# A change to a kernel

A Trainium2 kernel in Tile for eight cores. Each change is traced through the code before it is run; then its result is given, and at the end why.

## The inputs

From the reference program:

~~~python
D_MODEL = 1024
BATCH = 1
SEQ = 256
DEPTH = 2
N_MIXERS = 4
D_FF = 2816
N_MOD = 9
EPS = 1e-6
Q_BLOCK = 128
GRID_W = 64
POOL_WINDOWS = (2, 4, 8, 16)
N_POOL = len(POOL_WINDOWS)
POOL_GROUP = D_MODEL // N_POOL
DIFF_HEADS = 8
DIFF_HEAD_DIM = D_MODEL // DIFF_HEADS // 2
DIFF_V_DIM = 2 * DIFF_HEAD_DIM
ROPE_THETA = 500000.0
ROT_DIM = DIFF_HEAD_DIM // 4
GQA_HEADS = 8
GQA_KV_HEADS = 2
GQA_HEAD_DIM = D_MODEL // GQA_HEADS
GQA_GROUP = GQA_HEADS // GQA_KV_HEADS
GQA_Q_DIM = GQA_HEADS * GQA_HEAD_DIM
GQA_KV_DIM = GQA_KV_HEADS * GQA_HEAD_DIM
AXIAL_THETA = 10000.0
AXIAL_DIM = GQA_HEAD_DIM // 2
CONV_WIDTH = 3
kernel_name = "hybrid_interleaved_adaln_encoder"
_drawn_inputs = setup_float32
def setup_float32(seed: int = 0) -> dict:
    key = jax.random.key(0)
    ks = jax.random.split(key, 24)
    def nrm(k, shape, scale):
        return jax.random.normal(k, shape, jnp.float32) * scale
    D = D_MODEL
    return {
        "x": nrm(ks[0], (BATCH, SEQ, D), 1.0),
        "c": nrm(ks[1], (BATCH, D), 1.0),
        "mod_w": nrm(ks[2], (DEPTH, D, N_MOD * D), 0.5 * D ** -0.5),
        "mod_b": nrm(ks[3], (DEPTH, N_MOD * D), 0.02),
        "norm_g": 1.0 + nrm(ks[4], (DEPTH, 3, D), 0.1),
        "ffn_w_gu": nrm(ks[5], (DEPTH, 2, D, 2 * D_FF), D ** -0.5),
        "ffn_w_down": nrm(ks[6], (DEPTH, 2, D_FF, D), D_FF ** -0.5),
        "pool_w": nrm(ks[7], (N_POOL, POOL_GROUP, POOL_GROUP), POOL_GROUP ** -0.5),
        "pool_scale": 1.0 + nrm(ks[8], (D,), 0.1),
        "diff_w_qkv": nrm(ks[9], (D, 3 * D), D ** -0.5),
        "diff_lambda": nrm(ks[10], (4, DIFF_HEAD_DIM), 0.1),
        "diff_subln_g": 1.0 + nrm(ks[11], (DIFF_V_DIM,), 0.1),
        "diff_w_o": nrm(ks[12], (D, D), D ** -0.5),
        "gqa_w_qkv": nrm(ks[13], (D, GQA_Q_DIM + 2 * GQA_KV_DIM), D ** -0.5),
        "gqa_q_norm_g": 1.0 + nrm(ks[14], (GQA_HEAD_DIM,), 0.1),
        "gqa_k_norm_g": 1.0 + nrm(ks[15], (GQA_HEAD_DIM,), 0.1),
        "gqa_w_o": nrm(ks[16], (D, D), D ** -0.5),
        "conv_w_in": nrm(ks[17], (D, 3 * D), D ** -0.5),
        "conv_w": nrm(ks[18], (CONV_WIDTH, D), CONV_WIDTH ** -0.5),
        "conv_w_out": nrm(ks[19], (D, D), D ** -0.5),
        "final_g": 1.0 + nrm(ks[20], (D,), 0.1),
    }
def setup_float32(seed=0):
    import zlib
    import numpy as np
    out = dict(_drawn_inputs(seed))
    spreads = {}
    factors = {'diff_lambda': 2.956, 'diff_subln_g': 2.836}
    for name, (base, spread) in spreads.items():
        noise = np.random.default_rng([zlib.crc32(name.encode()), seed]).standard_normal(out[name].shape)
        drawn = base * np.exp(spread * noise) if base else spread * noise
        out[name] = __import__('jax').numpy.asarray(drawn.astype(out[name].dtype))
    for name, factor in factors.items():
        out[name] = (out[name] * factor).astype(out[name].dtype)
    return out
def setup_inputs():
    return {k: jnp.asarray(v).astype(jnp.bfloat16) for k, v in setup_float32(0).items()}
~~~

## The kernel

This version passes the check below.

~~~python
import math
import ml_dtypes
import numpy as np
import concourse.bass as bass
from concourse import mybir
F32 = mybir.dt.float32
BF = mybir.dt.bfloat16
I32 = mybir.dt.int32
ACTF = mybir.ActivationFunctionType
OP = mybir.AluOpType
AX = mybir.AxisListType
CORES = ("core_a", "core_b", "hbm")
EPS = 1e-6
FF = 352
LAM_INIT = 0.8 - 0.6 * math.exp(-0.3)
def input_shard_spec():
    return {
        "c": (None, CORES),
        "mod_w": (None, CORES, None),
        "ffn_w_down": (None, None, CORES, None),
        "diff_w_o": (CORES, None),
    }
def _tables():
    ident = np.eye(128, dtype=np.float32)
    rot = np.zeros((128, 128), np.float32)
    for b in (0, 64):
        for d in range(8):
            rot[b + d, b + d + 8] = -1.0
            rot[b + d + 8, b + d] = 1.0
    cb = np.concatenate([ident, rot.T, np.full((128, 128), 1.0 / 1024, np.float32),
                         np.full((128, 128), 1.0 / 128, np.float32), np.zeros((128, 256), np.float32)], axis=1)
    left = np.float32(EPS)
    for k in range(3):
        part = np.float32(ml_dtypes.bfloat16(left))
        cb[k, 512:640] = part
        left = np.float32(left - part)
    cb[0:3, 640:768] = 1.0
    inv = 1.0 / (500000.0 ** (np.arange(0, 16, 2, dtype=np.float64) / 16))
    ang = np.arange(256)[None, :] * inv[:, None]
    cs = np.ones((128, 256), np.float32)
    sn = np.zeros((128, 256), np.float32)
    for b in (0, 64):
        for h in (0, 8):
            cs[b + h:b + h + 8] = np.cos(ang)
            sn[b + h:b + h + 8] = np.sin(ang)
    rope = np.concatenate([cs, sn], axis=1)
    pool = np.zeros((8, 2, 96), np.float32)
    for r in range(8):
        for s in range(2):
            t = 128 * s + 16 * r + np.arange(16)
            for g, w in enumerate((2, 4, 8, 16)):
                cnt = np.clip(t + w // 2, 0, 256) - np.clip(t - w // 2, 0, 256)
                pool[r, s, g * 16:(g + 1) * 16] = 1.0 / cnt
            tw = 128 * s + 16 * r - 8 + np.arange(32)
            pool[r, s, 64:96] = (tw >= 0) & (tw < 256)
    pool = np.repeat(pool.reshape(8, 1, 192), 128, axis=1).reshape(1024, 192)
    return cb.astype(ml_dtypes.bfloat16), rope, np.ascontiguousarray(pool)
def kernel(tc, ins, outs):
    E = mybir.EngineType
    with tc.manual_schedule(engines={E.PE, E.DVE, E.Activation, E.Pool, E.SP}):
        _body(tc, ins, outs)
def _body(tc, ins, outs):
    nc = tc.nc
    v, sc, pe, gp = nc.vector, nc.scalar, nc.tensor, nc.gpsimd
    G = [list(range(8))]
    cb_np, rope_np, pool_np = _tables()
    cb_d = nc.inline_tensor(cb_np, name="cb_tab")
    rope_d = nc.inline_tensor(rope_np, name="rope_tab")
    pool_d = nc.inline_tensor(pool_np, name="pool_tab")
    with (
        tc.sbuf_pool(name="wt", bufs=1) as W,
        tc.sbuf_pool(name="wk", bufs=2) as K,
        tc.psum_pool(name="ps", bufs=3) as PS,
    ):
        def wt(shape, dt, name, tag=None):
            return W.tile(shape, dt, name=name, tag=tag or name)
        def ps_gu(shape=(128, 512), dt=F32):
            return PS.tile(list(shape), dt, name="gu", tag="gu", bufs=3)
        def ps_y(shape=(128, 512), dt=F32):
            return PS.tile(list(shape), dt, name="yp", tag="yp", bufs=3)
        def ps_r(shape=(128, 512), dt=F32):
            return PS.tile(list(shape), dt, name="rd", tag="rd", bufs=2)
        x_sb = wt([128, 2, 1024], BF, "x_sb", "wg11")
        xn = wt([128, 2, 1024], BF, "xn", "wu11")
        xTp = wt([128, 8, 272], BF, "xTp", "wd11")
        h0 = wt([128, 8, 272], BF, "h0", "wqkv")
        c_sb = wt([128, 1], BF, "c_sb")
        lamb = wt([128, 256], BF, "lamb")
        cb = wt([128, 768], BF, "cb")
        tr1 = wt([128, 128], BF, "tr1")
        tr2 = wt([128, 128], BF, "tr2")
        poolt = wt([128, 192], F32, "poolt")
        subg = wt([128, 1], BF, "subg")
        MP = ((0, 16), (16, 32), (48, 24))
        modw = [[None] * 3, [None] * 3]
        wg = [[None, None], [None, None]]
        wu = [[None, None], [None, None]]
        wd = [[None, None], [None, None]]
        late = {}
        def q_mod(l, i):
            b, n = MP[i]
            modw[l][i] = t = wt([128, n * 128], BF, f"modw{l}{i}", f"modw{i}")
            h = n * 64 if n > 16 else n * 128
            for k in range(0, n * 128, h):
                yield h * 128 * 2 / 3.3e5, t[:, k:k + h], ins["mod_w"][l][:, b * 128 + k:b * 128 + k + h]
        def q_gu(l, j, which):
            src = ins["ffn_w_gu"][l][j].rearrange("(c p) f -> p c f", p=128)
            t = (wg, wu)[which]
            t[l][j] = wt([128, 8, FF], BF, f"w{which}{l}{j}", f"w{'gu'[which]}{l}{j}")
            for k in range(0, 8, 4):
                yield 1.1, t[l][j][:, k:k + 4, :], src[:, k:k + 4, bass.ds(pid_s * FF + 2816 * which, FF)]
        def q_d(l, j):
            src = ins["ffn_w_down"][l][j]
            t = wd[l][j] = wt([128, 3, 1024], BF, f"wd{l}{j}")
            yield 1.56, t[:, 0:2, :], src[0:256, :].rearrange("(a p) d -> p a d", p=128)
            yield 0.6, t[0:96, 2, :], src[256:352, :]
        def q_small():
            yield 0.1, tr2[0:72, :], ins["mod_b"][1].rearrange("(b p) -> b p", p=128)
            yield 0.05, tr2[72:80, :], ins["pool_scale"].rearrange("(c p) -> c p", p=128)
            yield 0.05, tr2[80:88, :], ins["final_g"].rearrange("(c p) -> c p", p=128)
            yield 0.3, poolt[:], pool_d[bass.ds(pid_s * 128, 128), :]
            yield 0.2, lamb[:], ins["diff_lambda"].rearrange("a d -> (a d)").partition_broadcast(128)
            yield 0.1, subg[:], ins["diff_subln_g"].rearrange("(p a) -> p a", a=1)
        def q_pool():
            late["pw"] = t = wt([128, 8, 256], BF, "pw")
            yield 1.6, t[:], ins["pool_w"].rearrange("g (k p) e -> p (g k) e", p=128)
        def q_qkv():
            qsrc = ins["diff_w_qkv"].rearrange("(c p) f -> p c f", p=128)
            late["wqkv"] = t = wt([128, 8, 3, 128], BF, "wqkv")
            for i in range(3):
                yield 1.46, t[:, :, i, :], qsrc[:, :, bass.ds(pid_s * 128 + 1024 * i, 128)]
        def q_att():
            late["rope"] = t = wt([128, 512], F32, "rope")
            yield 0.8, t[:], rope_d[:, :]
            late["wo"] = t = wt([128, 1024], BF, "wo")
            yield 0.8, t[:], ins["diff_w_o"][:, :]
        def stream(*gens):
            for key, g in gens:
                for item in g:
                    yield key, item
                done.add(key)
        done = set()
        def pull(gen, budget=1e9, until=None, gate=None):
            while budget > 0 and (until is None or until not in done):
                got = next(gen, None)
                if got is None:
                    break
                _, (cost, o, i) = got
                ld = nc.sync.dma_start(out=o, in_=i)
                budget -= cost
                if gate is not None:
                    tc.add_manual_dep(ld.ins, gate.ins.name,
                                      mybir.DependencyInfo(mybir.DependencyClass.Sync, mybir.DependencyReason.DATA),
                                      reason="the send goes first")
        junk = wt([128, 2], F32, "junk")
        gp.memset(junk[:], 0.0)
        nc.sync.dma_start(out=x_sb[:, 0, :], in_=ins["x"][0][0:128, :])
        sc.dma_start(out=c_sb[:], in_=ins["c"].rearrange("a p -> p a"))
        nc.sync.dma_start(out=x_sb[:, 1, :], in_=ins["x"][0][128:256, :])
        sc.activation(out=junk[:], in_=junk[:], func=ACTF.Silu)
        pull(stream((None, q_mod(0, 0))))
        nc.sync.dma_start(out=cb[:], in_=cb_d[:, :])
        nc.sync.dma_start(out=tr1[0:72, :], in_=ins["mod_b"][0].rearrange("(b p) -> b p", p=128))
        nc.sync.dma_start(out=tr1[72:120, :], in_=ins["norm_g"].rearrange("l n (c p) -> (l n c) p", p=128))
        pid_s = nc.sync.partition_id()
        pid_v = nc.vector.partition_id()
        pull(stream((None, q_gu(0, 0, 1))))
        rest = stream(("gu00", q_gu(0, 0, 0)), ("m01", q_mod(0, 1)), ("wd00", q_d(0, 0)), ("m02", q_mod(0, 2)),
                      ("small", q_small()),
                      ("pw", q_pool()), ("gu01", q_gu(0, 1, 0)), ("gu01", q_gu(0, 1, 1)), ("wd01", q_d(0, 1)),
                      ("m10", q_mod(1, 0)), ("gu10", q_gu(1, 0, 0)), ("gu10", q_gu(1, 0, 1)), ("m11", q_mod(1, 1)),
                      ("wd10", q_d(1, 0)), ("m12", q_mod(1, 2)),
                      ("qkv", q_qkv()), ("att", q_att()), ("gu11", q_gu(1, 1, 0)), ("gu11", q_gu(1, 1, 1)),
                      ("wd11", q_d(1, 1)), ("end", iter(())))
        ident = cb[:, 0:128]
        rotT = cb[:, 128:256]
        ones_d = cb[:, 256:384]
        ones_e = cb[:, 384:512]
        eps3 = cb[0:3, 512:640]
        one3 = cb[0:3, 640:768]
        m_in = [[wt([128, n], F32, f"m_in{l}{i}") for i, (_, n) in enumerate(MP)] for l in range(2)]
        m_out = [[wt([128, 8, n], F32, f"m_out{l}{i}") for i, (_, n) in enumerate(MP)] for l in range(2)]
        rs_w = [32, 16, 16, 16, 16]
        rs_out = [[wt([128, 8, 8, rs_w[i]], BF, f"rs{i}{s}") for s in range(2)] for i in range(5)]
        ag_out = [[wt([128, 8, 8, 16], BF, f"ag{i}{s}") for s in range(2)] for i in range(4)]
        fin_out = [wt([128, 1024], BF, f"fo{s}") for s in range(2)]
        shared = [t[:] for t in fin_out] + [t[:] for a in rs_out + ag_out + m_out for t in a]
        nsem = len(shared)
        with tc.collective(replica_groups=G, shared_outs=shared, sems=nsem) as cc:
            sems = list(cc.sems)
            def send(out, src, last, budget=0.0, until=None, **kw):
                s = sems.pop(0)
                inc = cc.remote_dma_broadcast_einops(out, src, remote_sem=s, **kw)
                pull(rest, budget, until, gate=last)
                cc.wait_inc(s, inc, acquire=[out])
            def gather(out, src, last, budget=0.0):
                send(out, src, last, repeat="R p c w -> S p R c w", budget=budget)
            def scatter(out, src, last, budget=4.6):
                send(out, src, last, rearrange="R p S c w -> S p R c w", budget=budget)
            def need(key):
                pull(rest, until=key)
            def rsqrt(out, m):
                w = m.shape[-1]
                a = K.tile([128, w], F32, name="na_", tag=f"na{w}")
                v.tensor_scalar(out=out.bitcast(I32), in0=m.bitcast(I32), scalar1=-0.5, scalar2=1594953887.0,
                                op0=OP.mult, op1=OP.add)
                v.tensor_tensor(out=a[:], in0=out, in1=out, op=OP.mult)
                v.tensor_tensor(out=a[:], in0=a[:], in1=m, op=OP.mult)
                v.scalar_tensor_tensor(out=a[:], in0=a[:], scalar=-2.25330509, in1=a[:], op0=OP.add, op1=OP.mult)
                v.scalar_tensor_tensor(out=out, in0=a[:], scalar=2.28251872, in1=out, op0=OP.add, op1=OP.mult)
            zt = wt([128, 512], BF, "zt")
            v.memset(zt[:], 0.0)
            cact = wt([128, 1], BF, "cact")
            sc.activation(out=cact[:], in_=c_sb[:], func=ACTF.Silu)
            def mod_part(l, i, **kw):
                n = MP[i][1]
                p = ps_r()
                for b in range(n):
                    pe.matmul(p[:, b:b + 1], lhsT=modw[l][i][:, b * 128:(b + 1) * 128],
                              rhs=cact[:], start=True, stop=True)
                last = sc.activation(out=m_in[l][i][:], in_=p[:, 0:n], func=ACTF.Copy)
                send(m_out[l][i][:], m_in[l][i][:], last, repeat="R p b -> S p R b", **kw)
            mod = [wt([128, 72], F32, f"mod{l}") for l in range(2)]
            def mod_done(l, i):
                b0, n = MP[i]
                v.tensor_reduce(out=mod[l][:, b0:b0 + n], in_=m_out[l][i][:].rearrange("p r b -> p b r"),
                                axis=AX.X, op=OP.add)
                src = pt[l][:, b0:b0 + n]
                v.tensor_tensor(out=mod[l][:, b0:b0 + n], in0=mod[l][:, b0:b0 + n], in1=src, op=OP.add)
                for f, k in ((make_A, 0),) if i == 0 else ((make_G, 0), (make_A, 1)) if i == 1 else ((make_G, 1), (make_A, 2), (make_G, 2)):
                    f(l, k)
            v.memset(xTp[:, :, 0:8], 0.0)
            v.memset(xTp[:, :, 264:272], 0.0)
            v.memset(h0[:, :, 0:8], 0.0)
            v.memset(h0[:, :, 264:272], 0.0)
            ss = wt([128, 2], F32, "ss")
            rst = wt([128, 2], F32, "rst")
            sc.activation(out=xn[:, 0, :], in_=x_sb[:, 0, :], func=ACTF.Square, accum_out=ss[:, 0:1])
            v.scalar_tensor_tensor(out=xn[:, 1, :], in0=x_sb[:, 1, :], scalar=1.0, in1=x_sb[:, 1, :],
                                   op0=OP.mult, op1=OP.mult, accum_out=ss[:, 1:2])
            v.tensor_scalar(out=ss[:], in0=ss[:], scalar1=1.0 / 1024, scalar2=EPS, op0=OP.mult, op1=OP.add)
            rsqrt(rst[:], ss[:])
            for a in range(2):
                v.tensor_scalar(out=xn[:, a, :], in0=x_sb[:, a, :], scalar1=rst[:, a:a + 1], scalar2=None, op0=OP.mult)
            def warm(n, w=512):
                p = ps_gu()
                for _ in range(n):
                    pe.matmul(p[:, 0:w], lhsT=zt[:, 0:128], rhs=zt[:, 0:w], start=True, stop=True)
            warm(12)
            mod_part(0, 0, budget=1e9, until="wd00")
            warm(4)
            pt = [wt([128, n], F32, f"pt{n}") for n in (120, 88)]
            def tabs(t, i, n):
                p = ps_r((128, 1024), BF)
                pe.transpose(p[:, 0:n], t[0:n, :], ident[0:n, 0:n])
                sc.activation(out=pt[i][:], in_=p[:, 0:n], func=ACTF.Copy)
            tabs(tr1, 0, 120)
            xnp = [ps_y((128, 4, 256), BF) for _ in range(2)]
            for a in range(2):
                for c in range(8):
                    pe.transpose(xnp[c // 4][:, c % 4, a * 128:(a + 1) * 128], xn[:, a, c * 128:(c + 1) * 128], ident)
            gT = [[pt[0][:, 72 + (l * 3 + n) * 8:72 + (l * 3 + n) * 8 + 8] for n in range(3)] for l in range(2)]
            pscale = pt[1][:, 72:80]
            fing = pt[1][:, 80:88]
            def blk(l, j):
                return mod[l][:, 8 * j:8 * j + 8]
            A = [[wt([128, 8], F32, f"A{l}{n}") for n in range(3)] for l in range(2)]
            B = [[blk(l, 3 * n) for n in range(3)] for l in range(2)]
            Gt = [[wt([128, 8], F32, f"G{l}{n}") for n in range(3)] for l in range(2)]
            def make_A(l, n):
                v.scalar_tensor_tensor(out=A[l][n][:], in0=blk(l, 3 * n + 1), scalar=1.0, in1=gT[l][n],
                                       op0=OP.add, op1=OP.mult)
            def make_G(l, n):
                g = blk(l, 3 * n + 2)
                if n == 1 and l == 0:
                    v.tensor_tensor(out=Gt[l][n][:], in0=g, in1=pscale, op=OP.mult)
                else:
                    v.tensor_scalar(out=Gt[l][n][:], in0=g, scalar1=0.5 if n != 1 else 1.0, scalar2=None, op0=OP.mult)
            mod_done(0, 0)
            def affine(eng, out, in_, a, b):
                if eng is sc:
                    sc.activation(out=out, in_=in_, func=ACTF.Identity, scale=a, bias=b)
                else:
                    v.tensor_scalar(out=out, in0=in_, scalar1=a, scalar2=b, op0=OP.mult, op1=OP.add)
            for lo, hi in ((0, 136), (136, 256)):
                for c in (0, 4, 1, 5, 2, 6, 3, 7):
                    affine((sc, v)[c // 4], h0[:, c, 8 + lo:8 + hi], xnp[c // 4][:, c % 4, lo:hi],
                           A[0][0][:, c:c + 1], B[0][0][:, c:c + 1])
            xw = [wt([128, 8, 32], BF, f"xw{s}") for s in range(2)]
            def windows():
                for a in range(2):
                    p = ps_y((128, 8, 128), BF)
                    for c in range(8):
                        pe.transpose(p[:, c, :], x_sb[:, a, c * 128:(c + 1) * 128], ident)
                    v.tensor_copy(out=xTp[:, :, 8 + 128 * a:136 + 128 * a], in_=p[:])
                for s in range(2):
                    v.tensor_copy(out=xw[s][:], in_=xTp[:, :, bass.ds(pid_v * 16 + 128 * s, 32)])
            def ffn_gen(hch, n, l, j, ns, i_rs, s, budget=4.6, acts=(0, 2)):
                need(f"gu{l}{j}")
                hid = K.tile([128, 3, n], BF, name="hid", tag=f"hid{n}")
                for f in range(3):
                    m = 96 if f == 2 else 128
                    p = ps_gu()
                    ex = K.tile([128, n], F32, name="ex", tag="ex", bufs=3)
                    for k, w in ((1, wu[l][j]), (0, wg[l][j])):
                        for c in range(8):
                            pe.matmul(p[0:m, k * n:(k + 1) * n], lhsT=w[:, c, f * 128:f * 128 + m], rhs=hch(c),
                                      start=c == 0, stop=c == 7)
                        if k == 1:
                            yield
                    sc.activation(out=ex[0:m, :], in_=p[0:m, 0:n], func=ACTF.Silu)
                    v.tensor_tensor(out=hid[0:m, f, :], in0=ex[0:m, :], in1=p[0:m, n:2 * n], op=OP.mult)
                    yield
                need(f"wd{l}{j}")
                w = 32 if n == 144 else 16
                ys = K.tile([128, 8, 8, w], BF, name="ys", tag="ys")
                for cp in range(4):
                    p = ps_y()
                    for h in range(2):
                        c = 2 * cp + h
                        for f in range(3):
                            m = 96 if f == 2 else 128
                            pe.matmul(p[:, h * n:(h + 1) * n], lhsT=wd[l][j][0:m, f, c * 128:(c + 1) * 128],
                                      rhs=hid[0:m, f, :], start=f == 0, stop=f == 2)
                    last = evac(cp in acts, ys, p, n, cp, Gt[l][ns], w)
                    if cp == 3:
                        scatter(rs_out[i_rs][s][:], ys[:], last, budget)
                    yield
            def evac(act, ys, p, n, cp, gate, w):
                src = p[:, 0:2 * n]
                if act:
                    for h in range(2):
                        c = 2 * cp + h
                        view = bass.AP(src.tensor, src.offset + h * n, [list(src.ap[0]), [16, 8], [1, w]])
                        last = sc.activation(out=ys[:, :, c, :], in_=view, func=ACTF.Copy, scale=gate[:, c:c + 1])
                    return last
                view = bass.AP(src.tensor, src.offset, [list(src.ap[0]), [16, 8], [n, 2], [1, w]])
                g = gate[:, 2 * cp:2 * cp + 2].unsqueeze(1).unsqueeze(3).to_broadcast([128, 8, 2, w])
                return v.tensor_tensor(out=ys[:, :, 2 * cp:2 * cp + 2, :], in0=view, in1=g, op=OP.mult)
            def reduce_psum(rs, w, extra=None, bank=ps_r):
                p = bank((128, 8, w))
                if extra is not None:
                    pe.matmul(p[:], lhsT=ident, rhs=extra, start=True, stop=False)
                for r in range(8):
                    pe.matmul(p[:], lhsT=ident, rhs=rs[:, r, :, :], start=r == 0 and extra is None, stop=r == 7)
                return p
            def reduce_add(rs, x_old, w):
                p = reduce_psum(rs, w)
                x = K.tile([128, 8, w], F32, name="xr", tag=f"xr{w}", bufs=4)
                v.tensor_tensor(out=x[:], in0=p[:], in1=x_old, op=OP.add)
                return x
            def bc_c(t, w):
                return t.unsqueeze(2).to_broadcast([128, 8, w])
            def norm(x, w, a, b, out, sq_act=False):
                sq = K.tile([128, 8, w], BF, name="sq", tag=f"sq{w}")
                if sq_act:
                    sc.activation(out=sq[:], in_=x, func=ACTF.Square)
                else:
                    v.tensor_tensor(out=sq[:], in0=x, in1=x, op=OP.mult)
                xa = K.tile([128, 8, w], F32, name="xa", tag=f"xa{w}")
                v.tensor_tensor(out=xa[:], in0=x, in1=bc_c(a, w), op=OP.mult)
                p = ps_r((128, w))
                pe.matmul(p[:], lhsT=eps3, rhs=one3[:, 0:w], start=True, stop=False)
                yield
                for c in range(8):
                    pe.matmul(p[:], lhsT=ones_d, rhs=sq[:, c, :], start=False, stop=c == 7)
                r = K.tile([128, w], F32, name="rs", tag=f"rs{w}")
                rsqrt(r[:], p[:])
                yield
                rb = r[:].unsqueeze(1).to_broadcast([128, 8, w])
                if b is None:
                    return v.tensor_tensor(out=out, in0=xa[:], in1=rb, op=OP.mult)
                v.tensor_tensor(out=xa[:], in0=xa[:], in1=rb, op=OP.mult)
                return v.tensor_tensor(out=out, in0=xa[:], in1=b, op=OP.add)
            def norm_gather(x, l, n, i, s):
                h = K.tile([128, 8, 16], BF, name="hs", tag="hs", bufs=4)
                last = yield from norm(x, 16, A[l][n][:], bc_c(B[l][n], 16), h[:])
                gather(ag_out[i][s][:], h[:], last, 4.0 if i == 0 and s == 0 else 0.0)
            xc = [None, None]
            def chain(i_rs, s, l, n, i):
                xc[s] = reduce_add(rs_out[i_rs][s], xc[s][:], 16)
                yield from norm_gather(xc[s][:], l, n, i, s)
            def final_chain(s):
                xc[s] = reduce_add(rs_out[4][s], xc[s][:], 16)
                h = K.tile([128, 8, 16], BF, name="hs", tag="hs", bufs=4)
                yield from norm(xc[s][:], 16, fing, None, h[:])
                p = ps_gu((16, 8, 128), BF)
                for c in range(8):
                    pe.transpose(p[:, c, :], h[:, c, :], ident)
                ft = K.tile([16, 8, 128], BF, name="ft", tag="ys")
                sc.activation(out=ft[:, 0:4, :], in_=p[:, 0:4, :], func=ACTF.Copy)
                last = v.tensor_copy(out=ft[:, 4:8, :], in_=p[:, 4:8, :])
                send(fin_out[s][:], ft[:].rearrange("p c d -> p (c d)"), last, repeat="R p f -> S (R p) f")
            pinv = [poolt[:, 96 * s:96 * s + 64].rearrange("p (g t) -> p g t", g=4) for s in range(2)]
            pmask = [poolt[:, 96 * s + 64:96 * s + 96] for s in range(2)]
            def pool_chain(s):
                pw = late["pw"]
                bm = wt([128, 8, 32], F32, f"bm{s}")
                v.tensor_tensor(out=bm[:], in0=bc_c(B[0][1], 32),
                                in1=pmask[s].unsqueeze(1).to_broadcast([128, 8, 32]), op=OP.mult)
                x1 = reduce_psum(rs_out[0][s], 32, xw[s][:], ps_gu)
                h = K.tile([128, 8, 32], F32, name="hw", tag="hw")
                xk = K.tile([128, 8, 16], F32, name="xk", tag="xk")
                g = norm(x1[:], 32, A[0][1][:], bm[:], h[:], sq_act=True)
                next(g)
                sc.activation(out=xk[:], in_=x1[:, :, 8:24], func=ACTF.Copy)
                yield
                yield from g
                t2 = K.tile([128, 8, 32], F32, name="t2", tag="t2")
                t4 = K.tile([128, 6, 32], F32, name="t4", tag="t4")
                t8 = K.tile([128, 4, 32], F32, name="t8", tag="t8")
                t16 = K.tile([128, 2, 16], F32, name="t16", tag="t16")
                v.tensor_tensor(out=t2[:, :, 1:32], in0=h[:, :, 0:31], in1=h[:, :, 1:32], op=OP.add)
                v.tensor_tensor(out=t4[:, :, 2:31], in0=t2[:, 2:8, 1:30], in1=t2[:, 2:8, 3:32], op=OP.add)
                v.tensor_tensor(out=t8[:, :, 4:29], in0=t4[:, 2:6, 2:27], in1=t4[:, 2:6, 6:31], op=OP.add)
                v.tensor_tensor(out=t16[:], in0=t8[:, 2:4, 4:20], in1=t8[:, 2:4, 12:28], op=OP.add)
                d = K.tile([128, 8, 16], F32, name="pd", tag="pd")
                parts = (t2[:, 0:2, 8:24], t4[:, 0:2, 8:24], t8[:, 0:2, 8:24], t16[:])
                for g in range(4):
                    v.tensor_tensor(out=d[:, 2 * g:2 * g + 2, :], in0=parts[g],
                                    in1=pinv[s][:, g, :].unsqueeze(1).to_broadcast([128, 2, 16]), op=OP.mult)
                db = K.tile([128, 8, 16], BF, name="pdb", tag="pdb")
                v.tensor_tensor(out=db[:], in0=d[:], in1=h[:, :, 8:24], op=OP.subtract)
                yield
                p = ps_r((128, 8, 16))
                for g in range(4):
                    for e in range(2):
                        for k in range(2):
                            pe.matmul(p[:, 2 * g + e, :], lhsT=pw[:, 2 * g + k, e * 128:(e + 1) * 128],
                                      rhs=db[:, 2 * g + k, :], start=k == 0, stop=k == 1)
                x2 = K.tile([128, 8, 16], F32, name="x2", tag="x2")
                v.tensor_tensor(out=x2[:], in0=p[:], in1=bc_c(Gt[0][1][:], 16), op=OP.mult)
                v.tensor_tensor(out=x2[:], in0=x2[:], in1=xk[:], op=OP.add)
                xc[s] = x2
                yield from norm_gather(x2[:], 0, 2, 0, s)
            def hcols(i, s):
                return lambda c: ag_out[i][s][:, :, c, :]
            def run(*order):
                for g in order:
                    next(g, None)
            def pair(f, ch, mid=None, late_mid=None):
                run(f, f, f, f, ch, f, f, ch)
                if mid is not None:
                    mid()
                run(ch)
                if late_mid is not None:
                    late_mid()
                run(f, f, f, f)
                for g in (ch, f):
                    for _ in g:
                        pass
            fa = ffn_gen(lambda c: h0[:, c, 0:144], 144, 0, 0, 0, 0, 0, 4.0)
            run(*[fa] * 6)
            mod_part(0, 1, budget=1e9, until="small")
            windows()
            mod_done(0, 1)
            run(*[fa] * 4)
            fb = ffn_gen(lambda c: h0[:, c, 128:272], 144, 0, 0, 0, 0, 1, acts=(0, 2, 3))
            run(*[fb] * 6)
            tabs(tr2, 1, 88)
            need("m02")
            mod_part(0, 2)
            need("pw")
            pa = pool_chain(0)
            run(pa, fb, fb, pa, fb, fb, pa)
            mod_done(0, 2)
            pb = pool_chain(1)
            run(pa, pb, pa, pa, pb, pb)
            fa = ffn_gen(hcols(0, 0), 128, 0, 1, 2, 1, 0, 4.6)
            run(fa, fa, pb, fa, fa, pb, fa, fa, pb)
            def mods(l, i):
                need(f"m{l}{i}")
                mod_part(l, i)
            mods(1, 0)
            run(*[fa] * 4)
            mod_done(1, 0)
            pair(ffn_gen(hcols(0, 1), 128, 0, 1, 2, 1, 1), chain(1, 0, 1, 0, 1))
            pair(ffn_gen(hcols(1, 0), 128, 1, 0, 0, 2, 0), chain(1, 1, 1, 0, 1), lambda: mods(1, 1), lambda: mod_done(1, 1))
            lprod = K.tile([128, 2, 64], F32, name="lprod")
            lsum = K.tile([128, 2], F32, name="lsum")
            lexp = K.tile([128, 2], F32, name="lexp")
            nlam = wt([128, 1], F32, "nlam")
            lv = lamb[:].rearrange("p (a b d) -> p a b d", a=2, b=2)
            v.tensor_tensor(out=lprod[:], in0=lv[:, :, 0, :], in1=lv[:, :, 1, :], op=OP.mult)
            v.tensor_reduce(out=lsum[:], in_=lprod[:], axis=AX.X, op=OP.add)
            qz = [wt([128, 2, 128], BF, f"qz{s}") for s in range(2)]
            kz = wt([128, 256], BF, "kz")
            vz = [wt([128, 128], BF, f"vz{s}") for s in range(2)]
            gsub = wt([128, 1], F32, "gsub")
            v.tensor_scalar(out=gsub[:], in0=subg[:], scalar1=1.0 - LAM_INIT, scalar2=None, op0=OP.mult)
            for s in range(2):
                v.memset(qz[s][:], 0.0)
            pair(ffn_gen(hcols(1, 1), 128, 1, 0, 0, 2, 1), chain(2, 0, 1, 1, 2), lambda: mods(1, 2))
            need("att")
            wqkv, rope, wo = late["wqkv"], late["rope"], late["wo"]
            wos = wt([128, 1024], BF, "wos", "wo_s")
            sc.activation(out=lexp[:], in_=lsum[:], func=ACTF.Exp)
            def qkv(s):
                hc = hcols(2, s)
                pk, pq, pv = ps_gu(), ps_y(), ps_gu()
                for i, p in ((1, pk), (0, pq), (2, pv)):
                    if i == 2:
                        yield
                    for c in range(8):
                        pe.matmul(p[:, 0:128], lhsT=wqkv[:, c, i, :], rhs=hc(c), start=c == 0, stop=c == 7)
                    if i == 2:
                        break
                    qk = K.tile([128, 128], BF, name="qk", tag=f"qk{i}")
                    if i == 1:
                        kk = qk
                        v.tensor_copy(out=kk[:], in_=pk[:, 0:128])
                    else:
                        qq = qk
                        sc.activation(out=qq[:], in_=pq[:, 0:128], func=ACTF.Copy, scale=0.125)
                    if i == 0:
                        cs = rope[:, s * 128:s * 128 + 128]
                        sn = rope[:, 256 + s * 128:256 + s * 128 + 128]
                        for src, qside in ((kk, False), (qq, True)):
                            pr = ps_r((128, 128))
                            pe.matmul(pr[:], lhsT=rotT, rhs=src[:], start=True, stop=True)
                            t1 = K.tile([128, 128], F32, name="qt1", tag="qt1")
                            t2 = K.tile([128, 128], F32, name="qt2", tag="qt2")
                            v.tensor_tensor(out=t1[:], in0=src[:], in1=cs, op=OP.mult)
                            v.tensor_tensor(out=t2[:], in0=pr[:], in1=sn, op=OP.mult)
                            if not qside:
                                v.tensor_tensor(out=kz[:, s * 128:s * 128 + 128], in0=t1[:], in1=t2[:], op=OP.add)
                                yield
                            else:
                                for h in range(2):
                                    q = slice(64 * h, 64 * h + 64)
                                    v.tensor_tensor(out=qz[s][q, h, :], in0=t1[q, :], in1=t2[q, :], op=OP.add)
                vt = K.tile([128, 128], BF, name="vt", tag="vt")
                sc.activation(out=vt[:], in_=pv[:, 0:128], func=ACTF.Copy)
                pvt = ps_y((128, 128), BF)
                pe.transpose(pvt[:], vt[:], ident)
                sc.activation(out=vz[s][:], in_=pvt[:], func=ACTF.Copy)
            def attend(s):
                p = ps_gu((128, 2, 256))
                for h in range(2):
                    pe.matmul(p[:, h, :], lhsT=qz[s][:, h, :], rhs=kz[:], start=True, stop=True)
                nm = K.tile([128, 2], F32, name="nm", tag="nm")
                for h in range(2):
                    v.tensor_reduce(out=nm[:, h:h + 1], in_=p[:, h, :], axis=AX.X, op=OP.max, negate=True)
                yield
                P = K.tile([128, 2, 256], BF, name="P", tag="xa32")
                sm = K.tile([128, 2], F32, name="sm", tag="sm")
                for h in range(2):
                    sc.activation(out=P[:, h, :], in_=p[:, h, :], func=ACTF.Exp, bias=nm[:, h:h + 1],
                                  accum_out=sm[:, h:h + 1])
                yield
                rc = K.tile([128, 2], F32, name="rc", tag="rc")
                v.reciprocal(out=rc[:], in_=sm[:])
                dg = K.tile([128, 2, 128], BF, name="dg", tag="dg")
                v.tensor_scalar(out=dg[:, 0, :], in0=ident, scalar1=rc[:, 0:1], scalar2=None, op0=OP.mult)
                v.tensor_scalar(out=dg[:, 1, :], in0=ident, scalar1=rc[:, 1:2], scalar2=nlam[:], op0=OP.mult, op1=OP.mult)
                pa = ps_gu((128, 2, 128))
                for k in range(2):
                    for h in range(2):
                        pe.matmul(pa[:, k, :], lhsT=P[:, h, k * 128:(k + 1) * 128], rhs=dg[:, h, :], start=h == 0, stop=h == 1)
                aT = K.tile([128, 2, 128], BF, name="aT", tag="aT")
                v.tensor_copy(out=aT[:], in_=pa[:])
                yield
                po = ps_r((128, 128))
                for k in range(2):
                    pe.matmul(po[:], lhsT=aT[:, k, :], rhs=vz[k][:], start=k == 0, stop=k == 1)
                oq = K.tile([128, 128], F32, name="oq", tag="oq")
                so = K.tile([128, 1], F32, name="so", tag="so")
                sc.activation(out=oq[:], in_=po[:], func=ACTF.Square, accum_out=so[:])
                yield
                ro = K.tile([128, 1], F32, name="ro", tag="ro")
                v.tensor_scalar(out=so[:], in0=so[:], scalar1=1.0 / 128, scalar2=EPS, op0=OP.mult, op1=OP.add)
                rsqrt(ro[:], so[:])
                on = K.tile([128, 128], BF, name="on", tag="on")
                v.tensor_scalar(out=on[:], in0=po[:], scalar1=ro[:], scalar2=None, op0=OP.mult)
                pt_ = ps_r((128, 128), BF)
                pe.transpose(pt_[:], on[:], ident)
                onT = K.tile([128, 128], BF, name="onT", tag="onT")
                sc.activation(out=onT[:], in_=pt_[:], func=ACTF.Copy)
                yield
                y = K.tile([128, 8, 8, 16], BF, name="ys", tag="ys")
                for cp in (1, 0, 3, 2):
                    p = (ps_y, ps_gu)[cp % 2]()
                    for h in range(2):
                        c = 2 * cp + h
                        pe.matmul(p[:, h * 128:(h + 1) * 128], lhsT=wos[:, c * 128:(c + 1) * 128], rhs=onT[:], start=True, stop=True)
                    last = evac(cp in (0, 2), y, p, 128, cp, Gt[1][1], 16)
                scatter(rs_out[3][s][:], y[:], last)
            qa = qkv(0)
            run(qa, qa, qa)
            v.tensor_scalar(out=wos[:], in0=wo[:], scalar1=gsub[:], scalar2=None, op0=OP.mult)
            v.tensor_tensor(out=nlam[:], in0=lexp[:, 1:2], in1=lexp[:, 0:1], op=OP.subtract)
            v.tensor_scalar(out=nlam[:], in0=nlam[:], scalar1=-LAM_INIT, scalar2=None, op0=OP.add)
            cb2 = chain(2, 1, 1, 1, 2)
            run(cb2, cb2, cb2, cb2)
            mod_done(1, 2)
            warm(5)
            qb = qkv(1)
            run(qb)
            aa, ab = attend(0), attend(1)
            run(aa, qb, qb, aa, ab, aa, ab, aa, ab, aa, ab, aa, aa, ab, ab)
            sc.activation(out=junk[:], in_=nlam[:].to_broadcast([128, 2]), func=ACTF.Silu)
            ca = chain(3, 0, 1, 2, 3)
            run(*[ca] * 4)
            pair(ffn_gen(hcols(3, 0), 128, 1, 1, 2, 4, 0), chain(3, 1, 1, 2, 3))
            ca = final_chain(0)
            pair(ffn_gen(hcols(3, 1), 128, 1, 1, 2, 4, 1), ca)
            nc.sync.dma_start(out=outs[0][0][0:128, :], in_=fin_out[0][:])
            for _ in final_chain(1):
                pass
            nc.sync.dma_start(out=outs[0][0][128:256, :], in_=fin_out[1][:])
~~~

## The check

Each version is built for the chip and then run in the instruction-level simulator with its race detector on. The run must end, and the outputs must be finite and agree with the reference within bounds. A version can fail by a data race, a semaphore race, a deadlock, NaN or inf, wrong values, a read of memory that it has not written, or a refusal by the build. The simulator fills memory that was never written with NaN and refuses most reads of bytes that still belong to an earlier tile. Tile gives a tile its slot at its first write; tiles of one tag take their slots in the order in which the code first writes them, while other ready work may be reordered; a deadlock over slots is found when the kernel is built. The race detector takes semaphore waits and drains, with what follows from them, as order. Queue order serves between TensorE's matmuls and transposes, except in the row-tile case below; on another engine it does not order a compute instruction's write after an earlier compute instruction's read, whatever the distance. It also counts as data races, when nothing orders them, two engines on one PSUM bank and 32-partition quadrant, reads included; two matmuls from different row tiles of one tiling mode into one bank and quadrant; and two Pool instructions in which different Q7 cores both read or both write the same 16 partitions, the cores being counted from each operand's start partition. A wait on an engine's compute instruction covers its earlier compute instructions. Most reads of SBUF or PSUM bytes last written under another tensor's name are refused, padding included.

## Change 1, to the kernel above

~~~diff
--- before.py
+++ after.py
@@ -75,11 +75,10 @@
         def wt(shape, dt, name, tag=None):
             return W.tile(shape, dt, name=name, tag=tag or name)
         def ps_gu(shape=(128, 512), dt=F32):
-            return PS.tile(list(shape), dt, name="gu", tag="gu", bufs=3)
-        def ps_y(shape=(128, 512), dt=F32):
-            return PS.tile(list(shape), dt, name="yp", tag="yp", bufs=3)
+            return PS.tile(list(shape), dt, name="gu", tag="gu", bufs=5)
+        ps_y = ps_gu
         def ps_r(shape=(128, 512), dt=F32):
-            return PS.tile(list(shape), dt, name="rd", tag="rd", bufs=2)
+            return PS.tile(list(shape), dt, name="rd", tag="rd", bufs=1)
         x_sb = wt([128, 2, 1024], BF, "x_sb", "wg11")
         xn = wt([128, 2, 1024], BF, "xn", "wu11")
         xTp = wt([128, 8, 272], BF, "xTp", "wd11")
@@ -199,13 +198,15 @@
                 send(out, src, last, rearrange="R p S c w -> S p R c w", budget=budget)
             def need(key):
                 pull(rest, until=key)
-            def rsqrt(out, m):
+            def rsqrt(out, m, between=None):
                 w = m.shape[-1]
                 a = K.tile([128, w], F32, name="na_", tag=f"na{w}")
                 v.tensor_scalar(out=out.bitcast(I32), in0=m.bitcast(I32), scalar1=-0.5, scalar2=1594953887.0,
                                 op0=OP.mult, op1=OP.add)
                 v.tensor_tensor(out=a[:], in0=out, in1=out, op=OP.mult)
                 v.tensor_tensor(out=a[:], in0=a[:], in1=m, op=OP.mult)
+                if between is not None:
+                    between()
                 v.scalar_tensor_tensor(out=a[:], in0=a[:], scalar=-2.25330509, in1=a[:], op0=OP.add, op1=OP.mult)
                 v.scalar_tensor_tensor(out=out, in0=a[:], scalar=2.28251872, in1=out, op0=OP.add, op1=OP.mult)
             zt = wt([128, 512], BF, "zt")
@@ -344,13 +345,22 @@
                 for r in range(8):
                     pe.matmul(p[:], lhsT=ident, rhs=rs[:, r, :, :], start=r == 0 and extra is None, stop=r == 7)
                 return p
-            def reduce_add(rs, x_old, w):
-                p = reduce_psum(rs, w)
-                x = K.tile([128, 8, w], F32, name="xr", tag=f"xr{w}", bufs=4)
-                v.tensor_tensor(out=x[:], in0=p[:], in1=x_old, op=OP.add)
-                return x
+            xps = [PS.tile([128, 8, 16], F32, name=f"xps{s}", tag=f"xps{s}", bufs=1) for s in range(2)]
+            def seed(s, x):
+                xh = K.tile([128, 8, 16], BF, name="xh", tag="xh")
+                xl = K.tile([128, 8, 16], BF, name="xl", tag="xl")
+                v.tensor_copy(out=xh[:], in_=x)
+                v.tensor_tensor(out=xl[:], in0=x, in1=xh[:], op=OP.subtract)
+                pe.matmul(xps[s][:], lhsT=ident, rhs=xh[:], start=True, stop=False)
+                pe.matmul(xps[s][:], lhsT=ident, rhs=xl[:], start=False, stop=True)
+            def reduce_add(rs, s):
+                for r in range(8):
+                    pe.matmul(xps[s][:], lhsT=ident, rhs=rs[:, r, :, :], start=False, stop=r == 7,
+                              skip_group_check=True)
+                return xps[s]
             def bc_c(t, w):
                 return t.unsqueeze(2).to_broadcast([128, 8, w])
+            hook = [None]
             def norm(x, w, a, b, out, sq_act=False):
                 sq = K.tile([128, 8, w], BF, name="sq", tag=f"sq{w}")
                 if sq_act:
@@ -359,31 +369,30 @@
                     v.tensor_tensor(out=sq[:], in0=x, in1=x, op=OP.mult)
                 xa = K.tile([128, 8, w], F32, name="xa", tag=f"xa{w}")
                 v.tensor_tensor(out=xa[:], in0=x, in1=bc_c(a, w), op=OP.mult)
+                yield
                 p = ps_r((128, w))
                 pe.matmul(p[:], lhsT=eps3, rhs=one3[:, 0:w], start=True, stop=False)
-                yield
                 for c in range(8):
                     pe.matmul(p[:], lhsT=ones_d, rhs=sq[:, c, :], start=False, stop=c == 7)
                 r = K.tile([128, w], F32, name="rs", tag=f"rs{w}")
-                rsqrt(r[:], p[:])
+                rsqrt(r[:], p[:], lambda: hook[0] and hook[0]())
                 yield
                 rb = r[:].unsqueeze(1).to_broadcast([128, 8, w])
                 if b is None:
                     return v.tensor_tensor(out=out, in0=xa[:], in1=rb, op=OP.mult)
                 v.tensor_tensor(out=xa[:], in0=xa[:], in1=rb, op=OP.mult)
                 return v.tensor_tensor(out=out, in0=xa[:], in1=b, op=OP.add)
-            def norm_gather(x, l, n, i, s):
+            def norm_gather(x, l, n, i, s, sq_act=False):
                 h = K.tile([128, 8, 16], BF, name="hs", tag="hs", bufs=4)
-                last = yield from norm(x, 16, A[l][n][:], bc_c(B[l][n], 16), h[:])
+                last = yield from norm(x, 16, A[l][n][:], bc_c(B[l][n], 16), h[:], sq_act)
                 gather(ag_out[i][s][:], h[:], last, 4.0 if i == 0 and s == 0 else 0.0)
-            xc = [None, None]
             def chain(i_rs, s, l, n, i):
-                xc[s] = reduce_add(rs_out[i_rs][s], xc[s][:], 16)
-                yield from norm_gather(xc[s][:], l, n, i, s)
+                x = reduce_add(rs_out[i_rs][s], s)
+                yield from norm_gather(x[:], l, n, i, s, True)
             def final_chain(s):
-                xc[s] = reduce_add(rs_out[4][s], xc[s][:], 16)
+                x = reduce_add(rs_out[4][s], s)
                 h = K.tile([128, 8, 16], BF, name="hs", tag="hs", bufs=4)
-                yield from norm(xc[s][:], 16, fing, None, h[:])
+                yield from norm(x[:], 16, fing, None, h[:], True)
                 p = ps_gu((16, 8, 128), BF)
                 for c in range(8):
                     pe.transpose(p[:, c, :], h[:, c, :], ident)
@@ -422,7 +431,7 @@
                 db = K.tile([128, 8, 16], BF, name="pdb", tag="pdb")
                 v.tensor_tensor(out=db[:], in0=d[:], in1=h[:, :, 8:24], op=OP.subtract)
                 yield
-                p = ps_r((128, 8, 16))
+                p = ps_gu((128, 8, 16))
                 for g in range(4):
                     for e in range(2):
                         for k in range(2):
@@ -431,17 +440,24 @@
                 x2 = K.tile([128, 8, 16], F32, name="x2", tag="x2")
                 v.tensor_tensor(out=x2[:], in0=p[:], in1=bc_c(Gt[0][1][:], 16), op=OP.mult)
                 v.tensor_tensor(out=x2[:], in0=x2[:], in1=xk[:], op=OP.add)
-                xc[s] = x2
-                yield from norm_gather(x2[:], 0, 2, 0, s)
+                g = norm_gather(x2[:], 0, 2, 0, s)
+                next(g)
+                seed(s, x2[:])
+                yield
+                yield from g
             def hcols(i, s):
                 return lambda c: ag_out[i][s][:, :, c, :]
             def run(*order):
                 for g in order:
                     next(g, None)
             def pair(f, ch, mid=None, late_mid=None):
-                run(f, f, f, f, ch, f, f, ch)
+                run(f, f)
                 if mid is not None:
                     mid()
+                run(f, f, ch, f)
+                hook[0] = lambda: run(f)
+                run(ch)
+                hook[0] = None
                 run(ch)
                 if late_mid is not None:
                     late_mid()
@@ -467,7 +483,7 @@
             pb = pool_chain(1)
             run(pa, pb, pa, pa, pb, pb)
             fa = ffn_gen(hcols(0, 0), 128, 0, 1, 2, 1, 0, 4.6)
-            run(fa, fa, pb, fa, fa, pb, fa, fa, pb)
+            run(fa, fa, pb, fa, pb, fa, pb, pb, fa, fa)
             def mods(l, i):
                 need(f"m{l}{i}")
                 mod_part(l, i)
@@ -516,7 +532,7 @@
                         cs = rope[:, s * 128:s * 128 + 128]
                         sn = rope[:, 256 + s * 128:256 + s * 128 + 128]
                         for src, qside in ((kk, False), (qq, True)):
-                            pr = ps_r((128, 128))
+                            pr = ps_gu((128, 128))
                             pe.matmul(pr[:], lhsT=rotT, rhs=src[:], start=True, stop=True)
                             t1 = K.tile([128, 128], F32, name="qt1", tag="qt1")
                             t2 = K.tile([128, 128], F32, name="qt2", tag="qt2")
@@ -560,7 +576,7 @@
                 aT = K.tile([128, 2, 128], BF, name="aT", tag="aT")
                 v.tensor_copy(out=aT[:], in_=pa[:])
                 yield
-                po = ps_r((128, 128))
+                po = ps_gu((128, 128))
                 for k in range(2):
                     pe.matmul(po[:], lhsT=aT[:, k, :], rhs=vz[k][:], start=k == 0, stop=k == 1)
                 oq = K.tile([128, 128], F32, name="oq", tag="oq")
@@ -572,6 +588,7 @@
                 rsqrt(ro[:], so[:])
                 on = K.tile([128, 128], BF, name="on", tag="on")
                 v.tensor_scalar(out=on[:], in0=po[:], scalar1=ro[:], scalar2=None, op0=OP.mult)
+                yield
                 pt_ = ps_r((128, 128), BF)
                 pe.transpose(pt_[:], on[:], ident)
                 onT = K.tile([128, 128], BF, name="onT", tag="onT")
@@ -593,11 +610,11 @@
             cb2 = chain(2, 1, 1, 1, 2)
             run(cb2, cb2, cb2, cb2)
             mod_done(1, 2)
-            warm(5)
+            warm(7)
             qb = qkv(1)
             run(qb)
             aa, ab = attend(0), attend(1)
-            run(aa, qb, qb, aa, ab, aa, ab, aa, ab, aa, ab, aa, aa, ab, ab)
+            run(aa, qb, aa, ab, qb, ab, aa, ab, aa, ab, aa, aa, ab, aa, ab, ab)
             sc.activation(out=junk[:], in_=nlam[:].to_broadcast([128, 2]), func=ACTF.Silu)
             ca = chain(3, 0, 1, 2, 3)
             run(*[ca] * 4)
~~~

### Trace

1. The diff, hunk by hunk.
 a. Pool tags: `gu` has 5 slots, `ps_y = ps_gu`, `rd` has 1 slot.
 b. `rsqrt` takes a `between` callback after its two reads of `m`.
 c. `xps[0..1]` are PSUM tiles of one slot each; `seed` writes them, `reduce_add` accumulates into them; `xr16` and `xc` go.
 d. `norm` yields before its `ps_r` tile instead of after the eps matmul, and passes `hook` to `rsqrt`.
 e. `chain` and `final_chain` read `xps` with `sq_act=True`.
 f. `pool_chain` projects into `gu` and seeds between two norm steps.
 g. `pair` moves `mid` and runs one `f` step from the hook.
 h. The `pb` interleaving has ten entries.
 i. `pr` and `po` move to `gu`; `attend` gains a yield; `warm(7)`; a new order of `aa`, `ab`, `qb`.

2. PSUM space. `gu` 5, `rd` 1, `xps0` 1 and `xps1` 1 make 8 banks, the number the Trainium skill gives per partition in its PSUM page. Every tile is at most 2 KiB: `(128, 1024)` BF is 2048 bytes, `(128,8,128)` BF is 2048, `xps` is 8·16·4 = 512. In SBUF, `xh` and `xl` add 2·2·256 = 1024 bytes while `xr16` gives back 4·512. Space closes.

3. Can a single `rd` slot deadlock? That needs one `rd` tile to be still unread when the next is first written. The users are `mod_part` (matmuls, then one Copy), `tabs` (transpose, Copy), `norm` (matmuls, then `rsqrt`) and `pt_` in `attend` (transpose, Copy). In `norm`, `p` is read by `in0=m.bitcast(I32)` and `in1=m`, both before `between()`; the two later ops read only `a` and `out`. The eps matmul formerly sat before the yield, which would have held the slot across other steps; it now sits after it. `reduce_psum` is left only with `bank` given as `ps_gu`. The hook's `f` step opens no `rd`. No overlap exists.

4. Can five `gu` slots deadlock? Tiles take slots at first write, so `pv` created early holds nothing.
 Start: two `warm` tiles, two `xnp`, whose reads by `affine` precede the first FFN tile.
 FFN: each `p` spans two steps, one live tile; each `ps_y` tile is evacuated within its step.
 `pool_chain` step 1: `x1` is read by Square, `xa` and `xk` before the yield. Step 4: the projection is read by `x2` in the same step.
 `qkv` step 1 writes `pk`, `pq`, `pr`, all read before the yield; step 2 another `pr`; step 3 `pv` and `pvt`, read at once.
 At most one FFN tile is open beside a chain's tile here.

5. Attention order by hand. `attend` now has 7 steps: scores, exp, `pa`/`aT`, `po`, `on`, `pt_`, output. The list gives aa1, qb2, aa2, ab1, qb3, ab2, aa3, ab3, aa4, ab4, aa5, aa6, ab5, aa7, ab6, ab7: seven of each, and `qb` with the earlier one makes three.
 Is data ready? aa1 reads `kz`, whose second half is written in qb1. ab1 reads `qz[1]`, written in qb2. aa4 reads `vz[1]`, written in qb3. All precede.
 Live `gu` tiles peak with `po_a` and `po_b` after ab4; aa5 ends the first, ab5 the second, before aa7 opens four in turn. Even a fixed rotation of five slots meets no unread tile.

6. Residual in `xps`. `seed` issues `start=True` with `xh`, then `start=False` with `xl`; by the PSUM page of the Trainium skill the first clears the bank's bits and sets those of its columns, so the second adds. `reduce_add` then adds 8 terms with `start=False`. Nothing else lives in that bank, so no other `first_mm` clears the bits. Chains run in the order rs 1, 2, 3, 4 per `s`, the same sum as the old `xc`. The split keeps about 16 significant bits of `x2`, finer than the bf16 data added. Is each seeded first? `seed(0)` is in pa4, ahead of `chain(1,0,...)`; `seed(1)` is in pb4, ahead of `chain(1,1,...)`. Reading a partial sum between groups is allowed; the value is finite and complete.

7. Could ScalarE and VectorE collide on the `xps` bank? `norm` has Square on `sc` and `xa` on `v` reading one tile. They are two engines within one tensor, and Tile orders same-bank accesses of two engines within a tensor. The next `reduce_add` writes the same named tile after those reads, so a write-after-read edge is tracked too. `xa` has one PSUM input and one SBUF broadcast, which VectorE may take; `xl` has two SBUF inputs starting at partition 0. Legal.

8. Step counts in `pool_chain`. Yields: after `xk`, inside `norm` once, after `db`, after `seed`, inside the second `norm` once; six steps. pa: three, then `run(pa, pb, pa, pa, pb, pb)` gives 4, 5, 6, and pb 1, 2, 3. The new list holds pb four times: 4, 5, 6 and one empty `next` with a default. fa gets six steps. The gather of `ag_out[0][1]` is issued before the pair that reads it.

9. `pair` with the hook. f1, f2, mid, f3, f4, ch1, f5, then ch2 with f6 inside, ch3, f7 to f10. `next(f)` is called from within `ch`, a different generator, so no re-entry; `hook` is called once per `norm` and cleared. In f6 the VectorE product lands between ops on `a`, whose slot (`na16`) f does not use. At ch2, f5's `gu` tile is the only open one.

10. Does moving `mid` alter loads? `need("m11")` still comes after `need("gu10")` in f1 and before `need("wd10")` in f7; the gathers between have budget 0. So the pull order and weight allocation stay. `mod_done(1,1)` still precedes the evacuation that reads `Gt[1][0]`, and the next chain's `A[1][1]`. The count of sends and of popped semaphores does not change; the order is the same on all cores.

11. Row tiles: eps matmul with K=3 then K=128 into one bank. They are not two row tiles of one tiling mode, and queue order serves. `final_chain` runs its transposes after f6 is finished, with the `gu` slots free.

12. Weighing. Slot lifetimes, seed order, flags, step counts and load order all close. The riskiest new access is the `start=False` accumulation in `reduce_add` onto `xps[s]` across chains; the `start=True` in `seed` with the bank kept private closes it. The forecast is a pass, with some residue for the merged `gu` tag.

Verdict before the run: it passes the check (chance of passing: 87 in 100).

### Result

The version passed the check.

## Why change 1 passed

A near version deadlocked:

~~~text
concourse.bass_interp.DeadlockException: Deadlock detected!
Tile rd_720 (needed by I-721, InstMatmult from kernel.py::373) is waiting for a slot of tag 'rd' (without tag= or offset=, a tile's tag is its name) of pool 'ps' (bufs=1); all of that tag's slots are held by rd_694.
If the tiles on a line above must be live at the same time, raise bufs= for their tag or give some of them another tag.
Core 0, ins I-723, InstMatmult from kernel.py::376 deadlocked waiting for instruction I-721, InstMatmult from kernel.py::373 to start in instruction I-723
[cut]
~~~

From that version to this one:

~~~diff
--- before.py
+++ after.py
@@ -370,7 +370,7 @@
                 xa = K.tile([128, 8, w], F32, name="xa", tag=f"xa{w}")
                 v.tensor_tensor(out=xa[:], in0=x, in1=bc_c(a, w), op=OP.mult)
+                yield
                 p = ps_r((128, w))
                 pe.matmul(p[:], lhsT=eps3, rhs=one3[:, 0:w], start=True, stop=False)
-                yield
                 for c in range(8):
                     pe.matmul(p[:], lhsT=ones_d, rhs=sq[:, c, :], start=False, stop=c == 7)
@@ -432,5 +432,5 @@
                 v.tensor_tensor(out=db[:], in0=d[:], in1=h[:, :, 8:24], op=OP.subtract)
                 yield
-                p = ps_r((128, 8, 16))
+                p = ps_gu((128, 8, 16))
                 for g in range(4):
                     for e in range(2):
~~~

The riskiest place is the cut of tag `rd` to `bufs=1` while several generators interleave. What keeps it right is in `norm`: `yield` now stands before `p = ps_r((128, w))`. The eps matmul, the eight `ones_d` matmuls and both reads of `m` in `rsqrt` then fall in one step, so no `rd` tile stays open across a switch.

In the near version the eps matmul came before the `yield`. In `run(pa, pb, pa, pa, pb, pb)` the first `pa` there opens its second norm and yields with its tile held. `pb` then issues its own eps matmul, which needs the single slot. The `ones_d` matmuls that would finish `pa`'s tile come later on the same engine.

The message fits: counted from the hunk header, `kernel.py::373` is the eps matmul and `kernel.py::376` the `ones_d` matmul. I-721 waits for the slot held by rd_694, and I-723 waits for I-721. The message does not name the generators, but the code order does: after `pb`'s eps matmul comes one instruction, the Copy into `xk`, and then the first `ones_d` matmul of the resumed `pa`, just as I-723 follows I-721 by two. So rd_694 is `pa`'s tile and rd_720 `pb`'s. The other line that differs, the projection's move to `ps_gu`, is not this fault: that tile is written and read by `x2` within one step.

The rule comes from the message: a tile cannot take a slot whose holder is still live. The earlier passing kernel had the same early eps matmul, protected by `bufs=2` on `rd`.

The trace in hindsight. Step 3 decided it: the early eps matmul "would have held the slot across other steps; it now sits after it", which is the difference from the near version that removes the fault. Step 8 gives the order pa4, pb1, pa5 in which the old position fails. Recounted: 8 banks; seven steps each of `aa` and `ab`; four `pb` and six `fa` entries; six `pool_chain` steps. All agree with the code.



Step 12 ranked the `start=False` accumulation as riskiest; the near run failed on the `rd` slot instead. The pass settles, for the simulator, the residue left about the merged `gu` tag and the seeded `xps` sums. The chip was not run.

To carry over. When a PSUM tag is cut to one slot under interleaved generators, check that each tile's first write and last read fall in the same step, with no `yield` between them where another generator may open that tag.
